# A change to a kernel

A Trainium2 kernel in raw Bass. Each change is traced through the code before it is run; then its result is given, and at the end why.

## The inputs

From the reference program:

~~~python
D_MODEL = 1024
BATCH = 1
SEQ = 256
DEPTH = 2
N_MIXERS = 2
N_A = (DEPTH + 1) // 2
N_B = DEPTH // 2
EPS = 1e-6
M_HEADS = 8
M_DV = D_MODEL // M_HEADS
M_DK = M_DV // 2
M_CHUNK = 128
GATE_CAP = 15.0
A_IN = 2 * M_HEADS * M_DK + 2 * D_MODEL + 2 * M_HEADS
G_CHUNK = 128
G_FFN = 4 * D_MODEL
G_HALF = G_FFN // 2
G_GROUP = 128
G_GROUPS = G_HALF // G_GROUP
FFN_HIDDEN = 4 * D_MODEL
DEPTH_2 = 1
CHUNK = 64
Q_BLOCK = 128
ATT_HEADS = 8
ATT_HEAD_DIM = 64
ATT_WIDTH = ATT_HEADS * ATT_HEAD_DIM
IDX_HEADS = 8
IDX_DIM = 64
TOPK_MAX = 256
REL_BUCKETS = 32
REL_MAX_DIST = 1024
CONV_CH = 512
CONV_WIDTH = 31
N_BRANCH = 2
PEER_HEADS = 8
N_KEYS = 128
N_EXPERTS = N_KEYS * N_KEYS
PEER_QDIM = 256
PEER_HALF = PEER_QDIM // 2
PEER_TOPK = 16
PEER_TOKEN_BLOCK = 128
PLE_DIM = 256
IN_WIDTHS = (ATT_WIDTH, ATT_WIDTH, ATT_WIDTH, IDX_HEADS * IDX_DIM, IDX_DIM, IDX_HEADS, 2 * CONV_CH, N_BRANCH * D_MODEL)
_drawn_inputs = setup_inputs
def setup_inputs(seed=0):
    out = dict(first_inputs(seed))
    for name, value in second_inputs(seed + 1).items():
        if name != "x":
            out[name + "_2"] = value
    return out
def setup_inputs(seed=0):
    import zlib
    import numpy as np
    out = dict(_drawn_inputs(seed))
    spreads = {}
    factors = {'b_b_in': 3.69,
     'b_ln_b': 4.771,
     'rel_bias_2': 3.916,
     'b_gate_2': 7.805,
     'q_norm_g_2': 6.201,
     'k_norm_g_2': 6.072,
     'conv_b_2': 3.092,
     'conv_ln_b_2': 4.4,
     'ple_norm_g_2': 7.224}
    for name, (base, spread) in spreads.items():
        noise = np.random.default_rng([zlib.crc32(name.encode()), seed]).standard_normal(out[name].shape)
        drawn = base * np.exp(spread * noise) if base else spread * noise
        out[name] = __import__('jax').numpy.asarray(drawn.astype(out[name].dtype))
    for name, factor in factors.items():
        out[name] = (out[name] * factor).astype(out[name].dtype)
    return out
~~~

## The kernel

This version passes the check below. Parts that the changes do not touch are left out, as marked.

~~~python
from contextlib import ExitStack
import concourse.bass as bass
from concourse import mybir
ALU = mybir.AluOpType
ACT = mybir.ActivationFunctionType
F32 = mybir.dt.float32
F32R = mybir.dt.float32r
U32 = mybir.dt.uint32
AX_X = mybir.AxisListType.X
P = 128
TOK = 256
TT = TOK // P
D = 1024
DC = D // P
H = 8
# ... lines 16 to 27 left out
RELS = 384
# ... lines 29 to 32 left out
RING = 4
HALF = 2048
GBUF = 16
HEADS = 2
SLICE = HEADS * PK
# ... lines 38 to 44 stand in the diff
SPLIT = ("a_qk", "a_v", "a_o", "a_out", "up0", "down0", "b_u", "b_v", "b_out", "up1", "down1", "qi", "qkv", "glu",
         "out")
WIDE = ("a_v", "a_o", "a_out", "b_v", "qkv", "out")
LONG = {"down0": 4, "down1": 4, "b_out": 2}
FEWER = {"down0": 2, "down1": 2, "b_out": 2, "att": 2, "conv": 2}
BLOCKS = [(name, FEWER.get(name, n)) for name, n in UNITS]
ADA = {"ada0a": (0, 0), "ada0b": (0, 4), "ada0c": (0, 6), "ada0d": (0, 8), "ada0e": (0, 10), "ada1a": (1, 0),
       "ada1b": (1, 2), "ada1c": (1, 4), "ada1d": (1, 8), "ada1e": (1, 10), "ada1f": (1, 6)}
# ... lines 53 to 58 left out
def starts(table):
    out, at = {}, 0
    for name, n in table:
        out[name] = at
        at += n
    out["end"] = at
# ... lines 65 to 70 stand in the diff
def signal(name, i):
    units = {"down0": 4, "down1": 4, "b_out": 2, "att": 0.5, "conv": 0.5}.get(name, 1)
    halves = int(2 * units * (i + 1))
    if name in SPLIT:
        return "split_used", SPLIT0[name] + halves
    h = 2 * UNIT0[name] + halves - 1
    return f"raw_free{h % RING}", h // RING + 1
# ... lines 78 to 88 left out
def slot_source(wpack, name, j):
# ... lines 90 to 98 left out
    part = slice(j % 2 * HALF // 2, (j % 2 + 1) * HALF // 2)
    return wpack[h:h + step + 1:step, :, part].rearrange("h p n -> p h n")
def bcast(ap, axis, n):
    v = ap.unsqueeze(axis)
    shape = list(v.shape)
    shape[axis] = n
    return v.to_broadcast(shape)
def build(nc, A, out):
    with ExitStack() as ctx:
        sems = {}
        def sem(name):
            if name not in sems:
                sems[name] = ctx.enter_context(nc.semaphore(name))
            return sems[name]
        def sb(name, shape, dt=F32):
            return ctx.enter_context(nc.sbuf_tensor(name, shape, dt))
        ring = sb("ring", [P, RING, HALF])
        modf = sb("mod", [P, 10 * D])
        xs = sb("xs", [P, TT, D])
        with ExitStack() as whole:
            arena = whole.enter_context(nc.sbuf_tensor("arena", [P, 12808], F32))
# ... lines 120 to 127 left out
        ncols = sb("ncols", [P, 7, DC])
        small = sb("small", [P, 1216])
        cB = sb("cB", [P, DC, P])
# ... lines 131 to 134 left out
        ident = consts[:, 0:P]
# ... lines 136 to 140 left out
        def carve(buf, start, dims):
            n = 1
            for d in dims:
                n *= d
            v = buf[:, start:start + n]
            if len(dims) == 2:
                v = v.rearrange("p (a b) -> p a b", a=dims[0])
            elif len(dims) == 3:
                v = v.rearrange("p (a b c) -> p a b c", a=dims[0], b=dims[1])
            elif len(dims) == 4:
                v = v.rearrange("p (a b c d) -> p a b c d", a=dims[0], b=dims[1], c=dims[2])
            return v
# ... lines 153 to 164 left out
        mcol = tiny(2, 4, DC)
        scol = tiny(4, DC)
# ... lines 167 to 197 left out
        qc = carve(arena, 11784, (H, DV))
        hnrow = carve(arena, 10752, (D,))
# ... lines 200 to 205 stand in the diff
        junk = modf[:, 4 * D:5 * D]
        uT = carve(arena, 0, (GG, TOK))
# ... lines 208 to 210 left out
        gain0 = carve(arena, 0, (2, D))
        gain1 = carve(arena, 11264, (D,))
# ... lines 213 to 268 left out
        G = ctx.enter_context(nc.psum_tensor("G", [P, 2, 2, 512], F32))
        T = ctx.enter_context(nc.psum_tensor("T", [P, 2, 512], F32))
        M = ctx.enter_context(nc.psum_tensor("M", [P, 2, 512], F32))
        M8 = M[:, :, :].rearrange("p b (j n) -> p (b j) n", n=P)
        MP = M[:, :, :].rearrange("p b (j n) -> p b j n", n=P)
        raw_full = [sem(f"raw_full{i}") for i in range(RING)]
        raw_free = [sem(f"raw_free{i}") for i in range(RING)]
# ... lines 276 to 279 left out
        m_ready, m_free = sem("m_ready"), sem("m_free")
        block = ctx.enter_context(nc.Block())
        def block_done(eng, name, i):
            what, count = signal(name, i)
            eng.wait_ge(sem(what), count)
            return BLOCK0[name] + i
        def read_out(eng, name, i):
            b = BLOCK0[name] + i
            eng.wait_ge(g_free[b % 2], b // 2 + 1)
        def mod_part(l, m):
            at = m if l == 0 or m < 2 else 4 + m
            return modf[:, at * D:(at + 1) * D]
        def Gc(b):
            return G[:, b, :, :].rearrange("p a (c n) -> p (a c) n", n=TOK)
# ... lines 294 to 296 left out
        def _(sp):
            sp.dma_start(ccol, A["c"]).then_inc(sem("l_c"), 16)
# ... lines 299 to 304 stand in the diff
                    if name in LONG or name in WIDE:
                        dst = dst.rearrange("p (h n) -> p h n", h=2)
                    sp.dma_start(dst, slot_source(A["wpack"], name, j)).then_inc(raw_full[h % RING], 16)
                    if h == 2:
                        sp.dma_start(xs[:, :, :], A["x"].rearrange("(t p) d -> p t d", p=P)).then_inc(sem("x_loaded"), 16)
            for t in range(TT):
                for nb in range(2):
                    n = slice(nb * 512, (nb + 1) * 512)
                    sp.wait_ge(sem("out_done"), 2 * t + nb + 1)
                    sp.dma_start(out[t * P:(t + 1) * P, n], xs[:, t, n]).then_inc(sem("stored"), 16)
            sp.wait_ge(sem("stored"), 64)
        @block.gpsimd
        def _(pool):
# ... lines 318 to 329 stand in the diff
            for dst, name in ((qgain, "q_norm_g"), (kgain, "k_norm_g")):
                load(dst, A[name].partition_broadcast(P), "l_small")
# ... lines 332 to 339 stand in the diff
            pool.wait_ge(m_free, SPARE0["pv1"] + 1)
            for k in range(2):
                load(gain0[:, k, :], A["norm_g"][0, 2 * k + 1].partition_broadcast(P), "l_gain")
            pool.wait_ge(sem("x_ready"), 2)
            load(wsT, A["wsT"], "l_ws")
            load(lng, A["ln_g"].partition_broadcast(P), "l_sgu")
            load(lnb, A["ln_b"].partition_broadcast(P), "l_sgu")
# ... lines 347 to 383 left out
        def _(act):
            n_act = [0]
            def link(ins):
                n_act[0] += 1
                ins.then_inc(sem("act_step"), 1)
                act.wait_ge(sem("act_step"), n_act[0])
            made = [0]
            def split_high(q, raw):
                act.wait_ge(raw_full[raw % RING], 16 * (raw // RING + 1))
                if q >= 2:
                    act.wait_ge(split_used, q - 1)
                nc.scalar.activation(whi[:, q % 2, :], ring[:, raw % RING, :], ACT.Copy).then_inc(hi_done, 1)
# ... lines 396 to 409 left out
            def norm(n):
                if n == 0:
                    act.wait_ge(sem("x_loaded"), 16)
                    act.wait_ge(sem("consts_set"), 2)
                elif n == 5:
                    for i in range(2):
                        read_out(act, "out", i)
                else:
                    split_one(FIRST[n], 0, 0)
                    act.wait_ge(sem("x_ready"), n)
                for t in range(TT):
                    link(nc.scalar.activation(ybuf[:, t, :], xs[:, t, :], ACT.Square, accum_out=ss[:, t:t + 1]))
                nc.scalar.activation(std, ss, ACT.Sqrt, bias=epsc, scale=1.0 / D).then_inc(sem("norm_std"), 1)
                if n == 5:
                    return
                act.wait_ge(sem("norm_rstd"), n + 1)
                for t in range(TT):
                    nc.scalar.activation(ybuf[:, t, :], xs[:, t, :], ACT.Copy,
                                         scale=rstd[:, t:t + 1]).then_inc(sem("norm_xhat"), 1)
                if n == 0:
                    split_one(FIRST[n], 0, 0)
                if n < 5:
                    x_high(f"norm{n}")
                    split_one(FIRST[n], 0, 1)
            def post(name):
                y = ybuf if name == "a_out" else y2
                parts = LONG.get(name, 0)
                for nb in range(2):
                    for j in range(2 * parts * nb + 2, min(2 * parts * (nb + 1) + 2, 4 * parts)):
                        split_one(name, j // 2, j % 2)
                    b = block_done(act, name, nb)
                    nc.scalar.activation(y[:, :, nb * 512:(nb + 1) * 512], G[:, b % 2, :, :],
# ... lines 442 to 449 stand in the diff
                nc.scalar.activation(std, ss, ACT.Sqrt, bias=epsc, scale=1.0 / D).then_inc(sem("post_std"), 1)
            def ffn(f):
                for u in range(8):
                    split(*((f"up{f}", u + 1) if u < 7 else (f"down{f}", 0)))
                    b = block_done(act, f"up{f}", u)
# ... lines 455 to 469 left out
            for n, (dst, scale) in enumerate(((qT, 1.0), (kT, DK ** -0.5))):
                split(("a_qk", "a_v")[n], 1 - n)
                b = block_done(act, "a_qk", n)
                nc.scalar.activation(dst, Gc(b % 2), ACT.Copy, scale=scale).then_inc(g_free[b % 2], 1)
# ... lines 474 to 478 left out
            for nb in range(2):
                b = block_done(act, "a_v", nb)
                nc.scalar.activation(vtok[:, :, 4 * nb:4 * nb + 4, :].rearrange("p t h e -> p t (h e)"),
                                     G[:, b % 2, :, :], ACT.Copy).then_inc(g_free[b % 2], 1)
# ... lines 483 to 520 left out
            for t in range(TT):
                for r in range(2):
                    part = (slice(None), slice(8 * r, 8 * r + 8), slice(t * P, (t + 1) * P))
                    act.wait_ge(sem("gated"), 2 * t + r + 1)
                    nc.scalar.activation(uhT[part], uT[part], ACT.Copy).then_inc(sem("u_high"), 1)
# ... lines 526 to 533 left out
            def rectify(n):
                act.wait_ge(m_ready, SPARE0["dots"] + n + 1)
# ... lines 536 to 550 left out
            for n, dst in enumerate((qtok, ktok, vatt)):
# ... lines 552 to 560 left out
                nc.scalar.activation(dst, G[:, b % 2, :, :], ACT.Copy).then_inc(g_free[b % 2], 1)
# ... lines 562 to 595 left out
            def sub_scores(q):
                t, s = divmod(q, SLICES)
                act.wait_ge(m_ready, SPARE0["psc"] + q + 1)
# ... lines 599 to 621 left out
            def embed_square(t):
                act.wait_ge(sem("x_ready"), 5 + t)
                link(nc.scalar.activation(sig[:, t, :], xs[:, t, :], ACT.Square, accum_out=ss[:, t:t + 1]))
                nc.scalar.activation(std[:, t:t + 1], ss[:, t:t + 1], ACT.Sqrt, bias=epsc,
                                     scale=1.0 / D).then_inc(sem("norm_std"), 1)
# ... lines 627 to 649 left out
        def _(pe):
            def raw(h):
                pe.wait_ge(raw_full[h % RING], 16 * (h // RING + 1))
                return ring[:, h % RING, :].rearrange("p (k n) -> p k n", k=DC)
            def block_free(b):
                if b >= 2:
                    pe.wait_ge(g_free[b % 2], b // 2)
# ... lines 657 to 660 left out
            def wide(b, q, k0, lhs_hi, lhs_lo, first, last):
                wh, wl = [buf[:, q % 2, :].rearrange("p (h k n) -> p h k n", h=2, k=4) for buf in (whi, wlo)]
                for t in range(TT):
                    dst = G[:, b % 2, t, :].rearrange("p (h n) -> p h n", h=2)
                    for n, (lhs, w) in enumerate(((lhs_hi, wh), (lhs_lo, wh), (lhs_hi, wl))):
                        for k in range(4):
                            ins = nc.tensor.matmul(dst, lhs(t, k0 + k), w[:, :, k, :], start=(first and n + k == 0),
                                                   stop=(last and n == 2 and k == 3))
                ins.then_inc(split_used, 1)
            def rows(b, half, w, xT, first=True, last=True):
                for c in range(2):
                    ins = product(G[:, b % 2, half, c * TOK:(c + 1) * TOK], lambda k: w[:, k, c * P:(c + 1) * P],
                                  lambda k: xT[:, k, :], first, last)
# ... lines 674 to 679 stand in the diff
                    dst = G[:, b % 2, half, piece * TOK:(piece + 1) * TOK]
                    part = slice(piece * P, (piece + 1) * P)
                    terms = [(lambda k: wh[:, k, part], lambda k: hTh[:, k, :]),
                             (lambda k: wh[:, k, part], lambda k: hTl[:, k, :]),
                             (lambda k: wl[:, k, part], lambda k: hTh[:, k, :])]
                    for n, (lhs, rhs) in enumerate(terms):
                        ins = product(dst, lhs, rhs, n == 0, n == 2)
                ins.then_inc(split_used, 1)
            def simple(kind, xT, name, n=None, u0=0):
                for i in range(u0, u0 + (n or dict(UNITS)[name])):
                    b = BLOCK0[name] + i
                    block_free(b)
                    for half in range(2):
                        h = 2 * (UNIT0[name] + i) + half
                        if name in SPLIT:
                            pe.wait_ge(raw_free[h % RING], h // RING + 1)
                            q = SPLIT0[name] + 2 * i + half
                            if kind is rows:
                                split_half(b, half, q)
                            else:
                                wide(b, q, 4 * half, lambda t, k: hTh[:, k, t * P:(t + 1) * P],
                                     lambda t, k: hTl[:, k, t * P:(t + 1) * P], half == 0, half == 1)
                        else:
                            kind(b, half, raw(h), xT).then_inc(raw_free[h % RING], 1)
            def x_split(name):
                pe.wait_ge(sem("x_low"), 4 * (X_SPLIT.index(name) + 1))
            def long_sum(name, nb, lhs_hi, lhs_lo, ready):
                b, slots = BLOCK0[name] + nb, 2 * LONG[name]
                block_free(b)
                for s in range(slots):
                    h, q = 2 * UNIT0[name] + nb * slots + s, SPLIT0[name] + nb * slots + s
                    pe.wait_ge(raw_free[h % RING], h // RING + 1)
# ... lines 712 to 732 left out
            def norm(n):
                pe.wait_ge(sem("norm_xhat"), 2 * (n + 1))
                turn_stream(f"norm{n}", ybuf)
            def spare(name, i=0):
                n = SPARE0[name] + i
# ... lines 738 to 748 stand in the diff
            for t in range(TT):
                for k in range(DC):
                    ins = nc.tensor.matmul(M[:, 0, 16 * t:16 * t + 16], hT[:, k, t * P:(t + 1) * P], wgate[:, k, :],
                                           start=(k == 0), stop=(k == DC - 1))
            ins.then_inc(m_ready, 1)
            x_split("norm0")
            simple(rows, hT, "a_qk", 1)
# ... lines 756 to 760 left out
            ins.then_inc(m_ready, 1)
            simple(rows, hT, "a_qk", 1, 1)
            for t in range(TT):
# ... lines 764 to 769 left out
                ins.then_inc(m_ready, 1)
            simple(wide, hT, "a_v")
            simple(wide, hT, "a_o")
            for i in range(2):
                read_out(pe, "a_qk", i)
            turn("k_tok", 0, [flipped(kT[:, c, 0:P]) for c in range(4)])
            for t in range(TT):
                spare("score", t)
                for h in range(H):
                    r = slice(64 * (h % 2), 64 * (h % 2) + 64)
# ... lines 780 to 786 stand in the diff
            spare("c_loc")
            for c in range(4):
                ins = nc.tensor.matmul(M[:, c // 2, (c % 2) * 256:(c % 2) * 256 + 256], kw[:, c * P:(c + 1) * P],
                                       vtok[:, 0, 2 * c:2 * c + 2, :].rearrange("p h e -> p (h e)"),
                                       start=True, stop=True)
            ins.then_inc(m_ready, 1)
            turn("n_loc", 0, [(lambda dst, c=c: nc.tensor.matmul(dst[:, 0:1], kw[:, c * P:(c + 1) * P], ones[:, 0:1],
# ... lines 794 to 798 left out
            def pv(t):
# ... lines 800 to 804 left out
                ins.then_inc(m_ready, 1)
# ... lines 806 to 808 left out
            for c in range(4):
                ins = nc.tensor.matmul(M[:, c // 2, (c % 2) * 256:(c % 2) * 256 + 256], qT[:, c, P:2 * P], cbd[:, c, :],
                                       start=True, stop=True)
            ins.then_inc(m_ready, 1)
            turned("n_loc", 1)
# ... lines 814 to 825 stand in the diff
                with pe.Fori(0, 4) as i:
                    for u in range(2):
                        pe.wait_ge(g_free[u], i + (b0 + u) // 2)
                        for half in range(2):
                            h = h0 + 2 * u + half
                            pe.wait_ge(raw_free[h % RING], i + (h // RING + 1))
                            split_half(b0 + u, half, q0 + 2 * u + half)
# ... lines 833 to 835 left out
            norm(1)
            ffn(0)
            simple(modulation, cB, "ada1c")
            norm(2)
# ... lines 840 to 846 stand in the diff
                pe.wait_ge(sem("v_normed"), t + 1)
                for r in range(2):
# ... lines 849 to 852 left out
                                               start=True, stop=True)
                    ins.then_inc(m_ready, 1)
# ... lines 855 to 861 stand in the diff
            spare("kiwi")
            pe.wait_ge(sem("l_kiwi"), 16)
            for k in range(DC):
                nc.tensor.matmul(M[:, 0, 0:TOK], wkiwi[:, k, 0:2 * AH], hT[:, k, :], start=(k == 0), stop=(k == DC - 1))
            for t in range(TT):
                for k in range(DC):
                    ins = nc.tensor.matmul(M[:, 1, H * t:H * t + H], hT[:, k, t * P:(t + 1) * P],
                                           wkiwi[:, k, 2 * AH:], start=(k == 0), stop=(k == DC - 1))
            ins.then_inc(m_ready, 1)
            x_split("norm4")
            simple(rows, hT, "qi")
            for i, (t, h0, nh) in enumerate(((0, 0, 8), (1, 0, 4), (1, 4, 4))):
# ... lines 874 to 884 left out
                ins.then_inc(m_ready, 1)
            simple(wide, hT, "qkv", 2, 1)
            pe.wait_ge(sem("l_bgate"), 16)
            def gate_product(nb):
                b = BLOCK0["gates"] + nb
                block_free(b)
                for half in range(2):
                    h, c0 = 2 * (UNIT0["gates"] + nb) + half, 512 * nb + 256 * half
                    w = raw(h)
                    for t in range(TT):
                        dst = G[:, b % 2, t, 256 * half:256 * (half + 1)]
                        nc.tensor.matmul(dst, ones[0:1, :], bgrow[0:1, c0:c0 + 256], start=True, stop=False)
                        ins = product(dst, lambda k: hT[:, k, t * P:(t + 1) * P], lambda k: w[:, k, :], False)
                    ins.then_inc(raw_free[h % RING], 1)
# ... lines 899 to 907 left out
            def logits(i, t, h0, nh):
                spare("logit", i)
                keys = P * (t + 1)
                for h in range(h0, h0 + nh):
                    r = slice(64 * (h % 2), 64 * (h % 2) + 64)
                    s = (h - h0) // 2
                    dst = M[:, h % 2, s * keys:(s + 1) * keys]
# ... lines 915 to 917 left out
                ins.then_inc(m_ready, 1)
# ... lines 919 to 940 left out
            ins.then_inc(m_ready, 1)
# ... lines 942 to 945 left out
            for name, xT in (("att", attT), ("conv", cT)):
# ... lines 947 to 951 left out
                for nb in range(2):
# ... lines 953 to 960 left out
                    ins.then_inc(raw_free[h % RING], 1)
# ... lines 962 to 968 left out
            def sub_scores(q):
# ... lines 970 to 977 left out
                ins.then_inc(m_ready, 1)
            for q in range(STEPS):
                if q >= 2:
                    pe.wait_ge(sem("query_read"), q - 1)
                for half in range(2):
# ... lines 983 to 988 left out
                    ins.then_inc(raw_free[h % RING], 1)
# ... lines 990 to 1013 left out
            def embed_turn(t):
                pe.wait_ge(sem("x_ready"), 5 + t)
                dst = (T[:, :, :], G[:, 1, :, :])[t]
# ... lines 1017 to 1046 left out
        def _(dve):
            V = nc.vector
            n_dve = [0]
            def link(ins):
                n_dve[0] += 1
                ins.then_inc(sem("dve_step"), 1)
                dve.wait_ge(sem("dve_step"), n_dve[0])
# ... lines 1054 to 1057 left out
            def spare_done(name, i=0):
                dve.wait_ge(m_ready, SPARE0[name] + i + 1)
# ... lines 1060 to 1062 left out
            def block_read(ins, name, i):
                ins.then_inc(g_free[(BLOCK0[name] + i) % 2], 1)
            def copies(name, groups):
                for g, dst in enumerate(groups):
                    p = turn_done(name, g)
                    V.tensor_copy(dst, T[:, p, :]).then_inc(t_free[p], 1)
            made = [0]
            def split_low(q, raw):
                dve.wait_ge(hi_done, q + 1)
                V.tensor_tensor(wlo[:, q % 2, :], ring[:, raw % RING, :], whi[:, q % 2, :].bitcast(F32),
                                ALU.subtract).then_inc(raw_free[raw % RING], 1)
# ... lines 1074 to 1090 left out
            def turned_in(name):
                def evac(g):
                    p = turn_done(name, g)
                    V.tensor_copy(hT[:, 2 * g:2 * g + 2, :].rearrange("p c n -> p (c n)"), T[:, p, :]).then_inc(t_free[p], 1)
# ... lines 1095 to 1104 stand in the diff
                    part = mod_part(l, m)[:, k * 512:(k + 1) * 512]
# ... lines 1106 to 1117 stand in the diff
            def gain_row(l, half):
                dve.wait_ge(sem("l_gain"), 32 + 16 * l * (half + 1))
                part = mod_part(l, 3 * half + 2)
                V.tensor_tensor(part, part, gain0[:, half, :] if l == 0 else gain1, ALU.mult).then_inc(sem("gains"), 1)
                dve.wait_ge(sem("gains"), 2 * l + half + 1)
            def norm(n, filler=None):
                def reciprocal():
                    dve.wait_ge(sem("norm_std"), n + 1)
                    V.reciprocal(rstd, std).then_inc(sem("norm_rstd"), 1)
# ... lines 1127 to 1135 stand in the diff
                    p = turn_done(f"norm{n}", g)
                    for c in (2 * g, 2 * g + 1):
                        src = T[:, p, (c % 2) * TOK:(c % 2 + 1) * TOK]
                        if n < 4:
                            ins = V.tensor_scalar(hT[:, c, :], src, scol[:, n, c:c + 1],
                                                  mcol[:, n // 2, 2 * (n % 2), c:c + 1], ALU.mult, ALU.add)
                        else:
                            ins = V.tensor_scalar(hT[:, c, :], src, ncols[:, n, c:c + 1], None, ALU.mult)
                    ins.then_inc(t_free[p], 1)
                if n < 5:
                    x_parts(f"norm{n}", evac)
                    if n == 0:
                        split_one(FIRST[n], 0, 0)
                    split_one(FIRST[n], 0, 1)
                else:
                    for g in range(4):
                        evac(g)
                    reciprocal()
            def post(p):
                l, half = p // 2, p % 2
# ... lines 1156 to 1166 left out
            def squares(f):
                for u in range(8):
                    sq, part = fsq[:, u % 2, :, :], slice(4 * u, 4 * u + 4)
# ... lines 1170 to 1173 left out
                    V.tensor_tensor(flT[:, part, :], sq, fhT[:, part, :].bitcast(F32), ALU.subtract).then_inc(sem("f_low"), 1)
            def long_lows(name, j0, j1):
                for j in range(j0, j1):
                    split_one(name, j // 2, j % 2)
            V.memset(epsc, EPS).then_inc(sem("consts_set"), 1)
            V.memset(onec, 1.0).then_inc(sem("consts_set"), 1)
            V.memset(ones[:, :], 1.0).then_inc(sem("ones_set"), 1)
            link(V.memset(mprev[:, 0, :], 0.0))
# ... lines 1182 to 1198 stand in the diff
                                       ALU.add), "gates")
            dve.wait_ge(sem("gth"), 1)
            link(V.tensor_scalar(gii, gth[:, :, 0:H], CAP, None, ALU.mult))
            dve.wait_ge(sem("glf"), 1)
            V.tensor_scalar(glf, glf, -1.0, None, ALU.mult).then_inc(sem("logf"), 1)
            split("a_qk", 1)
# ... lines 1205 to 1207 left out
            for t in range(TT):
                V.tensor_tensor(diag[:, t, :, :], bcast(ident, 1, H), bcast(gr[:, t, :], 2, P), ALU.mult).then_inc(sem("diag"), 1)
# ... lines 1210 to 1237 left out
            V.tensor_tensor(kw.rearrange("p (h d) -> p h d", h=H), T[:, p, :].rearrange("p (h d) -> p h d", h=H),
                            bcast(wgt, 2, DK), ALU.mult).then_inc(t_free[p], 1)
            for t in range(TT):
                spare_done("score", t)
                dve.wait_ge(sem("decay"), H * (t + 1))
# ... lines 1243 to 1249 stand in the diff
            spare_read(V.tensor_copy(cbd[DK:P, :, DV:], m4[DK:P, :, DV:]), "c_loc")
            p = turn_done("n_loc", 0)
# ... lines 1252 to 1255 left out
            modulations("ada0e")
# ... lines 1257 to 1274 left out
            for t in range(TT):
                link(V.tensor_tensor(decT[:, t, :, :], dec[:, t, :, :], dec[:, t, :, :], ALU.mult))
                link(V.tensor_reduce(ssn[:, t, :], decT[:, t, :, :], AX_X, ALU.add))
                V.scalar_tensor_tensor(out=ssd[:, t, :], in0=ssn[:, t, :], scalar=1.0 / DV, in1=dabs[:, t, :],
                                       op0=ALU.mult, op1=ALU.mult).then_inc(sem("ssd"), 1)
            for t in range(TT):
                dve.wait_ge(sem("hroot"), t + 1)
                link(V.reciprocal(hfac[:, t, :], hroot[:, t, :]))
                link(V.tensor_tensor(hfac[:, t, :], hfac[:, t, :], dinv[:, t, :], ALU.mult))
# ... lines 1284 to 1310 stand in the diff
            V.tensor_tensor(wsT, wsT, bcast(upper, 1, GG), ALU.mult).then_inc(sem("ws_masked"), 1)
            for u in (1, 2, 3):
# ... lines 1313 to 1323 left out
            for t in range(TT):
# ... lines 1325 to 1327 left out
                dve.wait_ge(sem("ln_std"), t + 1)
                link(V.reciprocal(lnr[:, t:t + 1], lnstd[:, t:t + 1]))
                v = vsg[:, t, :]
# ... lines 1331 to 1337 stand in the diff
                for r in range(2):
                    spare_done("sv", 2 * t + r)
                    spare_read(V.tensor_tensor(svb, M8, bsrow[:, 8 * r:8 * r + 8, :], ALU.add), "sv", 2 * t + r)
# ... lines 1341 to 1343 left out
                for r in range(2):
                    c = slice(8 * r, 8 * r + 8)
                    part = (slice(None), c, slice(t * P, (t + 1) * P))
                    dve.wait_ge(sem("u_high"), 2 * t + r + 1)
                    V.tensor_tensor(ulT[t][:, c, :], uT[part], uhT[part].bitcast(F32),
                                    ALU.subtract).then_inc(sem("u_low"), 1)
# ... lines 1350 to 1356 stand in the diff
            post(2)
            norm(3, "ada1f")
            squares(1)
            long_lows("down1", 2, 16)
            post(3)
            norm(4)
# ... lines 1363 to 1401 left out
            for a, (src, gain) in enumerate(((qtok, qgain), (ktok, kgain))):
# ... lines 1403 to 1406 left out
                V.tensor_reduce(qss[:, a, :, :], qsq.rearrange("p t (h d) -> p t h d", h=H), AX_X, ALU.add).then_inc(sem("qss"), 1)
                dve.wait_ge(sem("qss"), a + 1)
            dve.wait_ge(sem("l_small"), 80)
            for a, (src, gain) in enumerate(((qtok, qgain), (ktok, kgain))):
# ... lines 1411 to 1416 left out
                V.tensor_tensor(v, v, bcast(gain, 1, TT * H), ALU.mult).then_inc(sem("qk_normed"), 1)
# ... lines 1418 to 1436 left out
            def normalise(t):
# ... lines 1438 to 1440 left out
                V.tensor_tensor(v, v, bcast(lrec[:, t, :], 2, P * (t + 1)), ALU.mult).then_inc(sem("probs_normed"), 1)
# ... lines 1442 to 1474 left out
            for t in range(TT):
# ... lines 1476 to 1482 left out
                V.tensor_tensor(v, v, clnb, ALU.add).then_inc(sem("cln"), 1)
# ... lines 1484 to 1499 left out
            for nb in range(2):
                y = ybuf[:, :, nb * 512:(nb + 1) * 512]
                V.tensor_tensor(y, y, gates[:, :, D + nb * 512:D + (nb + 1) * 512], ALU.add).then_inc(sem("mixed_c"), 1)
# ... lines 1503 to 1550 left out
            def choose(q, part):
# ... lines 1552 to 1559 left out
                else:
# ... lines 1561 to 1563 left out
                    V.scalar_tensor_tensor(out=eidx[:, t, s * SLICE:(s + 1) * SLICE],
                                           in0=i12[:, 0, h, :].rearrange("p h k -> p (h k)"), scalar=float(NKEYS),
                                           in1=i12[:, 1, h, :].rearrange("p h k -> p (h k)"),
                                           op0=ALU.mult, op1=ALU.add).then_inc(sem("eidx_ready"), 1)
# ... lines 1568 to 1598 left out
            def peer_done(t):
# ... lines 1600 to 1604 left out
                V.tensor_tensor(x, x, M[:, :, :], ALU.add).then_inc(sem("x_ready"), 1)
# ... lines 1606 to 1616 left out
            def embed_add(t):
                dve.wait_ge(sem("proj_done"), t + 1)
                for nb in range(2):
                    n = slice(nb * 512, (nb + 1) * 512)
                    dve.wait_ge(sem("ple_sig"), 2 * t + nb + 1)
                    V.tensor_tensor(sig[:, t, n], G[:, 0, nb, :], sig[:, t, n], ALU.mult).then_inc(sem("proj_read"), 1)
                    dve.wait_ge(sem("proj_read"), 2 * t + nb + 1)
                    V.tensor_tensor(xs[:, t, n], xs[:, t, n], sig[:, t, n], ALU.add).then_inc(sem("out_done"), 1)
# ... lines 1625 to 1651 left out
def kernel(**inputs):
# ... lines 1653 to 1687 left out
    onehot = (np.arange(32)[:, None] == bucket[None, :]).astype(np.float32)
# ... lines 1689 to 1709 left out
    A = {k: nc.dram_tensor(f"in_{k}", a.shape, F32, kind="ExternalInput").ap() for k, a in given.items()}
# ... lines 1711 to 1714 left out
~~~

## The check

Each version is built for the chip and then run in the instruction-level simulator with its race detector on. The run must end, and the outputs must be finite and agree with the reference within bounds. A version can fail by a data race, a semaphore race, a deadlock, NaN or inf, wrong values, a read of memory that it has not written, or a refusal by the build. The simulator fills memory that was never written with NaN and refuses most reads of bytes that still belong to an earlier tile.

## Change 1, to the kernel above

~~~diff
--- before.py
+++ after.py
@@ -38,7 +38,7 @@
 SLICES = H // HEADS
 STEPS = TT * SLICES
 DIAGS = 8
-UNITS = [("ada0a", 4), ("ada0b", 2), ("a_qk", 2), ("a_v", 2), ("a_o", 2), ("ada0c", 2), ("ada0d", 2),
+UNITS = [("ada0a", 4), ("a_qk", 2), ("a_v", 2), ("a_o", 2), ("ada0b", 2), ("ada0c", 2), ("ada0d", 2),
          ("ada0e", 2), ("ada1a", 2), ("a_out", 2), ("ada1b", 2), ("up0", 8), ("down0", 8), ("ada1c", 2), ("b_u", 4),
          ("b_v", 4), ("ada1d", 2), ("ada1e", 2), ("b_out", 4), ("ada1f", 2), ("up1", 8), ("down1", 8), ("qi", 1),
          ("glu", 2), ("qkv", 3), ("gates", 4), ("att", 1), ("conv", 1), ("out", 2), ("peer_q", 8), ("ple", 2)]
@@ -65,6 +65,8 @@
     return out
 UNIT0, BLOCK0, TURN0, SPARE0 = starts(UNITS), starts(BLOCKS), starts(TURNS), starts(SPARES)
 SPLIT0 = starts([(name, 2 * n * (name in SPLIT)) for name, n in UNITS])
+COLUMNS = ("ada0a", "ada0c", "ada0d", "ada1a", "ada1b", "ada1d", "ada1f")
+PAIRED = [2 * (UNIT0[name] + i) for name, n in UNITS if name in COLUMNS for i in range(n)]
 FIRST = ("a_qk", "up0", "b_u", "up1", "qi")
 RAW_OF = [2 * UNIT0[name] + i for name, n in UNITS if name in SPLIT for i in range(2 * n)]
 X_SPLIT = ["norm0", "mix_a", "norm1", "norm2", "norm3", "norm4", "mix_c"]
@@ -200,6 +202,10 @@
         relwork = carve(arena, 11784, (RELS,))
         onehot = carve(arena, 12168, (RELS,))[0:32, :]
         relb = carve(arena, 12552, (H,))[0:32, :]
+        brows = modf[0:8 * DC, 7 * D:7 * D + P]
+        bcol = carve(modf, 7 * D + P, (2, 4, DC))
+        eye32 = carve(modf, 7 * D + 2 * P, (32,))
+        picked = carve(modf, 7 * D + 3 * P, (4, 32))
         fhT, flT = [carve(buf, 0, (FF // P, TOK)) for buf in (fh, fl)]
         fsq = carve(modf, 2 * D, (2, 4, TOK))
         y2 = carve(modf, 2 * D, (TT, D))
@@ -299,6 +305,9 @@
             for name, n in UNITS:
                 for j in range(2 * n):
                     h = 2 * UNIT0[name] + j
+                    if h >= RING and h - RING in PAIRED:
+                        sp.wait_ge(raw_free[(h + 1) % RING], h // RING)
+                        sp.sem_inc(raw_free[h % RING], 1)
                     if h >= RING:
                         sp.wait_ge(raw_free[h % RING], h // RING)
                     dst = ring[:, h % RING, :]
@@ -318,12 +327,15 @@
             def load(dst, src, name):
                 pool.dma_start(dst, src).then_inc(sem(name), 16)
             load(consts[:, :], A["consts"], "l_consts")
-            load(modf[:, 0:2 * D], A["ada_b"][0, 0:2 * D].partition_broadcast(P), "l_mod0a")
+            for l in range(2):
+                for k in range(2):
+                    r = 2 * DC * (2 * l + k)
+                    load(brows[r:r + 2 * DC, :], A["ada_b"][l, 3 * k * D:(3 * k + 2) * D].rearrange("(c p) -> c p", p=P),
+                         "l_brows")
             load(ncols[:, :, :], A["ncols"], "l_ncols")
             load(onehot[:, :], A["onehot"], "l_rel")
             load(relb[:, :], A["rel_bias"], "l_rel")
             read_out(pool, "ada0a", 1)
-            load(modf[:, 2 * D:6 * D], A["ada_b"][0, 2 * D:].partition_broadcast(P), "l_mod0")
             load(wgate[:, :, :], A["wgate"], "l_wgate")
             load(bif[:, :], A["b_if"].partition_broadcast(P), "l_bif")
             load(hnrow, A["hnorm_g"].partition_broadcast(P), "l_hnorm")
@@ -332,8 +344,9 @@
             for dst, name in ((cwcol, "conv_w"), (cbcol, "conv_b"), (bucol, "bu")):
                 load(dst, A[name], "l_small")
             pool.wait_ge(sem("columns0"), 1)
-            load(modf[:, 0:2 * D], A["ada_b"][1, 0:2 * D].partition_broadcast(P), "l_mod1")
-            load(modf[:, 6 * D:], A["ada_b"][1, 2 * D:].partition_broadcast(P), "l_mod1")
+            for l in range(2):
+                for m in (2, 5):
+                    load(mod_part(l, m), A["ada_b"][l, m * D:(m + 1) * D].partition_broadcast(P), f"l_mod{l}")
             pool.wait_ge(m_free, SPARE0["rel"] + 1)
             pool.dma_start(rel_dram, relwork[0:H, :]).then_inc(sem("rel_out"), 16)
             pool.wait_ge(sem("rel_out"), 16)
@@ -442,8 +455,6 @@
                                          ACT.Copy).then_inc(g_free[b % 2], 1)
                 for nb in range(2):
                     read_out(act, name, nb)
-                if name == "down0":
-                    act.wait_ge(sem("columns1"), 1)
                 for t in range(TT):
                     spare = hT[:, 4 * t:4 * t + 4, :].rearrange("p a b -> p (a b)") if name == "a_out" else junk
                     link(nc.scalar.activation(spare, y[:, t, :], ACT.Square, accum_out=ss[:, t:t + 1]))
@@ -674,6 +685,20 @@
                 return ins
             def modulation(b, half, w, xT):
                 return product(G[:, b % 2, 0, half * 256:(half + 1) * 256], lambda k: xT[:, k, :], lambda k: w[:, k, :])
+            def modulation_columns(name):
+                for i in range(dict(UNITS)[name]):
+                    b, h = BLOCK0[name] + i, 2 * (UNIT0[name] + i)
+                    block_free(b)
+                    for half in range(2):
+                        raw(h + half)
+                    s = h % RING
+                    w = ring[:, s:s + 2, :].rearrange("p s (k c n) -> p s k c n", k=DC, c=2)
+                    for k in range(DC):
+                        for j in range(4):
+                            r = slice(32 * j, 32 * j + 32)
+                            dst = G[r, b % 2, 0, 0:P].rearrange("p (s c n) -> p s c n", s=2, c=2)
+                            ins = nc.tensor.matmul(dst, cB[:, k, 0:32], w[:, :, k, :, r], start=(k == 0), stop=(k == DC - 1))
+                    ins.then_inc(raw_free[(h + 1) % RING], 1)
             def split_half(b, half, q):
                 wh, wl = [buf[:, q % 2, :].rearrange("p (k n) -> p k n", k=DC) for buf in (whi, wlo)]
                 for piece in range(2):
@@ -738,11 +763,12 @@
                 if n >= 1:
                     pe.wait_ge(m_free, n)
             pe.wait_ge(sem("cB"), 1)
-            simple(modulation, cB, "ada0a")
+            modulation_columns("ada0a")
             pe.wait_ge(sem("l_rel"), 32)
-            nc.tensor.matmul(M[0:H, 0, 0:RELS], relb[:, :], onehot[:, :], start=True, stop=True).then_inc(m_ready, 1)
-            simple(modulation, cB, "ada0b")
             pe.wait_ge(sem("l_consts"), 16)
+            pe.wait_ge(sem("l_brows"), 64)
+            nc.tensor.matmul(M[0:H, 0, 0:RELS], relb[:, :], onehot[:, :], start=True, stop=True)
+            nc.tensor.transpose(M[:, 1, 0:8 * DC], brows, ident[0:8 * DC, 0:8 * DC]).then_inc(m_ready, 1)
             norm(0)
             spare("gates")
             pe.wait_ge(sem("l_wgate"), 16)
@@ -780,7 +806,11 @@
                     ins = nc.tensor.matmul(MP[:, h % 2, h // 2, :], qT[r, h // 2, t * P:(t + 1) * P],
                                            kT[r, h // 2, t * P:(t + 1) * P], start=True, stop=True)
                 ins.then_inc(m_ready, 1)
-                simple(modulation, cB, ("ada0c", "ada0d")[t])
+                if t == 0:
+                    simple(modulation, cB, "ada0b")
+                else:
+                    modulation_columns("ada0c")
+                    modulation_columns("ada0d")
             for i in range(2):
                 read_out(pe, "a_v", i)
             turned("k_tok", 1)
@@ -814,12 +844,12 @@
             turn("qn", 0, [(lambda dst, c=c: nc.tensor.matmul(dst[:, 0:2], qT[:, c, P:2 * P], nbd[:, c, :],
                                                               start=True, stop=True)) for c in range(4)])
             pv(1)
-            simple(modulation, cB, "ada1a")
+            modulation_columns("ada1a")
             pe.wait_ge(sem("mixed_a"), 2)
             turn_stream("mix_a", ybuf)
             x_split("mix_a")
             simple(wide, hT, "a_out")
-            simple(modulation, cB, "ada1b")
+            modulation_columns("ada1b")
             def ffn(f):
                 x_split(f"norm{2 * f + 1}")
                 h0, q0, b0 = 2 * UNIT0[f"up{f}"], SPLIT0[f"up{f}"], BLOCK0[f"up{f}"]
@@ -840,7 +870,7 @@
             x_split("norm2")
             simple(rows, hT, "b_u")
             simple(wide, hT, "b_v")
-            simple(modulation, cB, "ada1d")
+            modulation_columns("ada1d")
             simple(modulation, cB, "ada1e")
             pe.wait_ge(sem("ws_masked"), 1)
             for t in range(TT):
@@ -855,7 +885,7 @@
             for nb in range(2):
                 long_sum("b_out", nb, lambda t, k: uhT[:, k, t * P:(t + 1) * P], lambda t, k: ulT[t][:, k, :],
                          lambda s: pe.wait_ge(sem("u_low"), 4))
-            simple(modulation, cB, "ada1f")
+            modulation_columns("ada1f")
             norm(3)
             ffn(1)
             norm(4)
@@ -1095,10 +1125,7 @@
                 x_parts(name, evac)
             def modulations(name):
                 l, first = ADA[name]
-                if name == "ada0a":
-                    dve.wait_ge(sem("l_mod0a"), 16)
-                else:
-                    dve.wait_ge(sem(f"l_mod{l}"), 16 + 16 * l)
+                dve.wait_ge(sem(f"l_mod{l}"), 32)
                 for i in range(dict(UNITS)[name]):
                     b = block_done(dve, name, i)
                     m, k = (first + i) // 2, (first + i) % 2
@@ -1106,12 +1133,17 @@
                     block_read(V.tensor_tensor(part, part, G[:, b % 2, 0, :], ALU.add), name, i)
                 for i in range(dict(UNITS)[name]):
                     read_out(dve, name, i)
-            def column(l, m, k):
-                work = carve(modf, 4 * D, (DC, P)) if (l, k) in ((1, 0), (1, 1)) else carve(
-                    arena, 8192 if (l, k) < (0, 2) else 10240, (DC, P))
-                link(V.tensor_tensor(work, mod_part(l, m).rearrange("p (c n) -> p c n", n=P),
-                                     bcast(ident, 1, DC), ALU.mult))
-                link(V.tensor_reduce(mcol[:, l, k, :], work, AX_X, ALU.add))
+            def columns(name):
+                l, first = ADA[name]
+                for i in range(dict(UNITS)[name]):
+                    b = block_done(dve, name, i)
+                    m, half = (first + i) // 2, (first + i) % 2
+                    part = mcol[:, l, m - m // 3, 4 * half:4 * half + 4]
+                    block_read(V.tensor_tensor(picked, G[:, b % 2, 0, 0:P].rearrange("p (c n) -> p c n", c=4),
+                                               bcast(eye32, 1, 4), ALU.mult), name, i)
+                    read_out(dve, name, i)
+                    link(V.tensor_reduce(part, picked, AX_X, ALU.add))
+                    link(V.tensor_tensor(part, part, bcol[:, l, m - m // 3, 4 * half:4 * half + 4], ALU.add))
             def scale_column(l, half):
                 link(V.scalar_tensor_tensor(out=scol[:, 2 * l + half, :], in0=mcol[:, l, 2 * half + 1, :], scalar=1.0,
                                             in1=ncols[:, 2 * l + half, :], op0=ALU.add, op1=ALU.mult))
@@ -1127,9 +1159,7 @@
                 if n < 5:
                     reciprocal()
                 if filler:
-                    modulations(filler)
-                if n == 3:
-                    column(1, 3, 2)
+                    (modulations if filler == "ada1c" else columns)(filler)
                 if 0 < n < 5:
                     split_one(FIRST[n], 0, 0)
                 def evac(g):
@@ -1182,17 +1212,17 @@
             dve.wait_ge(sem("csig"), 1)
             link(V.tensor_tensor(cact, ccol, csig, ALU.mult))
             V.tensor_copy(cB[:, :, :], bcast(cact, 2, P)).then_inc(sem("cB"), 1)
-            modulations("ada0a")
             dve.wait_ge(sem("l_consts"), 16)
             dve.wait_ge(sem("l_ncols"), 16)
+            link(V.tensor_reduce(eye32, ident.rearrange("p (g i) -> p i g", g=4), AX_X, ALU.add))
             spare_done("rel")
+            link(V.tensor_copy(bcol.rearrange("p l m c -> p (l m c)"), M[:, 1, 0:8 * DC]))
             spare_read(V.tensor_copy(relwork[0:H, :], M[0:H, 0, 0:RELS]), "rel")
-            column(0, 0, 0)
-            column(0, 1, 1)
+            columns("ada0a")
             V.scalar_tensor_tensor(out=scol[:, 0, :], in0=mcol[:, 0, 1, :], scalar=1.0, in1=ncols[:, 0, :],
                                    op0=ALU.add, op1=ALU.mult).then_inc(sem("columns0"), 1)
             dve.wait_ge(sem("columns0"), 1)
-            norm(0, "ada0b")
+            norm(0)
             dve.wait_ge(sem("l_bif"), 16)
             spare_done("gates")
             spare_read(V.tensor_tensor(gin, M[:, 0, 0:32].rearrange("p (t n) -> p t n", t=TT), bcast(bif[:, :], 1, TT),
@@ -1243,7 +1273,11 @@
                 d = par(dec[:, t, :, :])
                 spare_read(V.tensor_tensor(d, MP, d, ALU.mult), "score", t)
                 link(V.tensor_reduce(rsum[:, t, :], dec[:, t, :, :], AX_X, ALU.add))
-                modulations(("ada0c", "ada0d")[t])
+                if t == 0:
+                    modulations("ada0b")
+                else:
+                    columns("ada0c")
+                    columns("ada0d")
             spare_done("c_loc")
             m4 = M[:, :, :].rearrange("p b (c n) -> p (b c) n", n=2 * DV)
             link(V.tensor_copy(cbd[0:DK, :, 0:DV], m4[0:DK, :, 0:DV]))
@@ -1284,27 +1318,19 @@
                 link(V.tensor_tensor(dec[:, t, :, :], dec[:, t, :, :], bcast(hfac[:, t, :], 2, DV), ALU.mult))
                 V.tensor_tensor(ybuf[:, t, :], dec[:, t, :, :].rearrange("p h n -> p (h n)"), osig[:, t, :],
                                 ALU.mult).then_inc(sem("mixed_a"), 1)
-            modulations("ada1a")
+            columns("ada1a")
             split_one("a_out", 0, 0)
             turned_in("mix_a")
             split_one("a_out", 0, 1)
             split("a_out", 1)
-            column(0, 3, 2)
-            column(0, 4, 3)
             scale_column(0, 1)
             gain_row(0, 0)
             gain_row(0, 1)
             post(0)
             norm(1, "ada1b")
             squares(0)
-            long_lows("down0", 2, 4)
-            column(1, 0, 0)
-            long_lows("down0", 4, 6)
-            column(1, 1, 1)
-            V.scalar_tensor_tensor(out=scol[:, 2, :], in0=mcol[:, 1, 1, :], scalar=1.0, in1=ncols[:, 2, :],
-                                   op0=ALU.add, op1=ALU.mult).then_inc(sem("columns1"), 1)
-            dve.wait_ge(sem("columns1"), 1)
-            long_lows("down0", 6, 16)
+            long_lows("down0", 2, 16)
+            scale_column(1, 0)
             post(1)
             norm(2, "ada1c")
             dve.wait_ge(sem("l_ws"), 16)
@@ -1331,7 +1357,7 @@
                 link(V.tensor_scalar(v, v, mv[:, t, 0:1], lnr[:, t:t + 1], ALU.subtract, ALU.mult))
                 link(V.tensor_tensor(v, v, lng, ALU.mult))
                 V.tensor_tensor(v, v, lnb, ALU.add).then_inc(sem("v_normed"), 1)
-                modulations(("ada1d", "ada1e")[t])
+                (columns, modulations)[t](("ada1d", "ada1e")[t])
             for i in range(4):
                 read_out(dve, "b_u", i)
             for t in range(TT):
@@ -1350,7 +1376,6 @@
                 split_one("b_out", 0, t)
             gain_row(1, 0)
             long_lows("b_out", 2, 4)
-            column(1, 4, 3)
             scale_column(1, 1)
             long_lows("b_out", 4, 8)
             gain_row(1, 1)
~~~

### Trace

1. Diff, in order.
- `UNITS`: `ada0b` moves behind `a_o`; this shifts `UNIT0` and `BLOCK0`, and so the counts.
- `COLUMNS`, `PAIRED`: the even slots of seven modulation units.
- Views `brows`, `bcol`, `eye32`, `picked` in `modf` from 7*D.
- SP: an extra wait on `raw_free[(h + 1) % RING]` and a `sem_inc` of `raw_free[h % RING]`.
- Pool: four bias-row loads on `l_brows`; gate biases only, on `l_mod0` and `l_mod1`.
- ACT: the `columns1` wait is removed.
- PE: `modulation_columns`, writing G in four 32-partition strips; a transpose of `brows` into M bank 1; changed call places.
- DVE: `column` becomes `columns`; the order at the start changes; `columns1` is gone.

2. Unit order. PE now runs `ada0a`, `a_qk`, `a_v`, `a_o`, then `ada0b` at t=0 and `ada0c`, `ada0d` at t=1 of the score loop. That is the new table's order. DVE takes `ada0b`, then `ada0c` and `ada0d`, in the same loop. The packing in `kernel` is left out.

3. Ring release. For a paired h=0, PE increments `raw_free[1]` once, after the last matmul on both slots. When SP comes to h=4, 4-4=0 is in `PAIRED`. It waits `raw_free[1] >= 1`, adds 1 to `raw_free[0]`, then waits `raw_free[0] >= 1`. At h=5 it waits `raw_free[1] >= 1`. For h=2 the same goes through `raw_free[3]`, when SP comes to h=6. Could two increments meet one wait? Increment n+1 of `raw_free[0]` needs slot h+4 to be loaded, which follows increment n. The count is ordered. `signal` gives the odd half, `h = 2 * UNIT0[name] + halves - 1`, which is the one PE increments, so `block_done` also fits.

4. Shapes of `modulation_columns`. `ring[:, s:s+2, :]` has s of 0 or 2 and stays inside four slots. 2048 = 8*2*128, so `w[:, :, k, :, r]` is [128, 2, 2, 32]. The destination is `G[r, b % 2, 0, 0:P]` as [32, 2, 2, 32]. Strip j holds modulation column 128*(2s+c)+32j+n. Four accumulation groups are open at once, but in four quadrants. The Trainium skill's PSUM page makes `first_mm` clear only the bank and quadrants written, so the groups are independent. Strip 3 starts at partition 96; the TensorE page lists 0/32/64/96 as tile positions. Whether the builder's matmul takes 96 without an explicit position is not printed; a small risk remains.

5. Values. `eye32` sums `ident` over g, giving 1 where i = p mod 32. `picked` keeps column 128c+p, and the reduce yields the column form. `m - m // 3` maps 0,1,3,4 to 0,1,2,3. The bias rows are 16*(2l+k) to +16, so the transposed 64 columns are (l, 2k+m', c), which matches `bcol` as (2, 4, DC). VectorE reads one PSUM input in `columns`; `picked` is complete when `read_out` passes. Values close.

6. `modf`. `mod_part(1, 2)` is at 6*D and `mod_part(1, 5)` at 9*D; `mod_part(0, 2)` and `(0, 5)` are at 2*D and 5*D. `brows` to `picked` fill 7*D to 7*D+512, which no remaining printed modulation part covers, and `junk` is 4*D to 5*D. `brows` is read after `pe.wait_ge(sem("l_brows"), 64)`, the full count of four DMAs.

7. Start order on PE. The lines are `pe.wait_ge(sem("cB"), 1)`, `modulation_columns("ada0a")`, the waits for `l_rel`, `l_consts`, `l_brows`, the rel matmul, and the transpose `.then_inc(m_ready, 1)`. `ada0a` has four units, so b = 0, 1, 2, 3.
- i=0, b=0: `block_free` does nothing; slots 0 and 1 are read, `raw_free[1]` becomes 1.
- i=1, b=1: nothing to wait for; slots 2 and 3, `raw_free[3]` becomes 1.
- i=2, b=2: `if b >= 2: pe.wait_ge(g_free[b % 2], b // 2)` waits `g_free[0] >= 1`.

8. Who raises `g_free[0]` to 1? It must be the reader of block 0. That is `block_read(...)` in `columns("ada0a")`, i=0, which increments `g_free[(BLOCK0[name] + i) % 2]`. The other printed increments belong to later blocks, such as ACT's evacuation of `a_qk`, whose block is 4 and whose `block_done` needs PE to have got past `ada0a`.

9. Start order on DVE. After `cB` it waits for `l_consts` and `l_ncols`, both loaded by Pool before `read_out(pool, "ada0a", 1)`, so those arrive. It forms `eye32`. Then comes `spare_done("rel")`, that is `dve.wait_ge(m_ready, SPARE0["rel"] + 1)`, at least 1. Only after that come the `bcol` copy, the `relwork` copy and `columns("ada0a")`.

10. Can `m_ready` reach 1 before `g_free[0]` does? Its first increment on PE is the one on the transpose, behind all four units of `ada0a`, and PE stands at unit 2. DVE waits for the transpose; the transpose waits behind PE's unit 2; unit 2 waits for DVE's read of block 0. The loop is closed: `g_free[0]` stays 0 and `m_ready` stays 0. In the earlier code `modulations("ada0a")` stood before `spare_done("rel")`, so DVE freed both G halves while PE went on; the change moves the wait in front because `columns` now adds `bcol`.

11. Does another engine break the loop? Pool waits in `read_out(pool, "ada0a", 1)` for `g_free[1] >= 1`, which also needs `columns`. SP can refill the first four slots and then stops at h=8, whose paired slot 4 is never released. ACT's norm 0 can run some way, but `xhat` goes to PE's `norm(0)`, which is behind the blocked wait. No printed line on ACT, Pool or SP increments `g_free[0]` or `m_ready` this early.

12. Remaining places. The removed `columns1` wait in `post("down0")` went with `column(1, …)`, whose scratch was `junk`'s bytes; no DVE scratch is left there. `columns` for `ada1a` to `ada1f` follows PE's order with no spare wait turned round in the printed lines. In the score loop DVE waits for `score` t, which PE signals before the modulation of t, so that pairing does not close a cycle.

13. Weighing. The cycle in steps 7 to 10 is met on every schedule within the first few matmul units, before any output. The position of strip 96 and `sp.sem_inc` could draw a refusal earlier, but no printed rule forbids either. The forecast is a deadlock: PE at `g_free[0] >= 1`, DVE at `m_ready`.

Verdict before the run: it deadlocks (chance of passing: 3 in 100).

### Result

The version deadlocked.

~~~text
DeadlockException: Deadlock detected!
simulate(): machine quiescent with 19 timeline(s) still parked — deadlock:
  core 0 I-2600: parked on SemWait { wait: SyncWait { sync_type: semaphore, id: 171, ant_name: Some("norm_rstd"), wait_mode: sem_ge_imm, wait_value: Some(1), wait_reg: None }, receive_overhead_ns: 8 }
  core 0 I-3964: parked on SemWait { wait: SyncWait { sync_type: semaphore, id: 110, ant_name: Some("g_free0"), wait_mode: sem_ge_imm, wait_value: Some(1), wait_reg: None }, receive_overhead_ns: 12 }
  core 0 I-502: parked on SemWait { wait: SyncWait { sync_type: semaphore, id: 111, ant_name: Some("g_free1"), wait_mode: sem_ge_imm, wait_value: Some(1), wait_reg: None }, receive_overhead_ns: 8 }
[cut]
~~~

## Trying a fix

Step 10 found it: in the cut message, I-3964 at `g_free0` with `wait_value: Some(1)` fits PE's third unit of `ada0a`, and I-502 at `g_free1` fits Pool's `read_out`. A repair must raise `m_ready` before `ada0a` needs DVE, so PE's order changes and DVE keeps `bcol` ready.

~~~diff
--- before.py
+++ after.py
@@ -764,5 +764,4 @@
                     pe.wait_ge(m_free, n)
             pe.wait_ge(sem("cB"), 1)
-            modulation_columns("ada0a")
             pe.wait_ge(sem("l_rel"), 32)
             pe.wait_ge(sem("l_consts"), 16)
@@ -770,4 +769,5 @@
             nc.tensor.matmul(M[0:H, 0, 0:RELS], relb[:, :], onehot[:, :], start=True, stop=True)
             nc.tensor.transpose(M[:, 1, 0:8 * DC], brows, ident[0:8 * DC, 0:8 * DC]).then_inc(m_ready, 1)
+            modulation_columns("ada0a")
             norm(0)
             spare("gates")
~~~

The rel matmul and the transpose need only Pool loads issued before its `read_out`, so `m_ready` reaches 1 without `g_free`. DVE then fills `bcol` and frees each block of `ada0a` as PE proceeds. No count changes, and `norm(0)` still follows. The remaining risks were hidden by the first stop: the strip at partition 96, the ordering seen for `sp.sem_inc`, and left-out users of `modf` from 7*D. They leave a moderate chance of failure. Chance of passing: 72 in 100.

The patched version passed the check.

The pass confirms that the cycle is gone and that strip 96, `sp.sem_inc` and the left-out users of `modf` do not fail the check; it was not run on a chip. The patch cures the fault and keeps the change whole. It gives up starting `ada0a` before `l_rel`, `l_consts` and `l_brows` arrive. "need only Pool loads" is too narrow: `pe.wait_ge(sem("cB"), 1)` still stands in front. No other printed place needs mending. "A repair must raise `m_ready` before `ada0a` needs DVE" is too strict: DVE could also read each block of `ada0a` into `mcol` first, and wait for the transpose only before it adds `bcol`. Nor was all of the doubt about strip 96 hidden by the first stop: the version that deadlocked had been built, so the build had already taken that strip, and only its values were still open.

## Why change 1 failed

The deciding rule, that a wait whose count is not yet reached is met only by an increment that can still arrive, comes from the code. Before the change `modulations("ada0a")` preceded `spare_done("rel")` and used no result of PE's spare work, so DVE emptied both G halves first. The waits are real semaphore waits, so a chip would hang too (not run).

The trace in hindsight. Steps 7 to 10 hold and decided it; DVE's wait at `spare_done("rel")` follows from the code. Some side statements are false or too wide. Step 1: "the even slots of seven modulation units"; `COLUMNS` has seven names but 16 units, 4 + 6*2, so `PAIRED` has 16 entries. Step 12: "`columns` for `ada1a` to `ada1f`"; `ada1c` and `ada1e` go through `modulations`, leaving four names. Step 12 is also too wide in "`column(1, …)`, whose scratch was `junk`'s bytes": that holds for k of 0 and 1, while `column(1, 3, 2)` and `column(1, 4, 3)` worked in `arena` from 10240. Step 11 leaves out that ACT stops before it makes any `xhat`, at `norm_rstd`. None of these touches the verdict. The doubts in steps 4 and 13, strip 96 and `sp.sem_inc`, also stand in the patched version, which built and ran; that settles them for the check, not for a chip. Step 2 leaves the packing in `kernel` to left-out lines; the patched version's right values bear it out.

To carry over. When a reader of a double-buffered PSUM block gains a new input made by the same producer engine, check that the producer does not need a buffer freed before it issues that input, where the reader frees that buffer only after its wait for the input. The producer can issue the input earlier, or the reader can free the buffer before it waits. Here, with DVE's wait in front of all its reads, the transpose had to precede the third unit of `ada0a`.
